# A change to a kernel

A Trainium2 kernel in raw Bass for eight cores. Each change is traced through the code before it is run; then its result is given, and at the end why.

## The inputs

From the reference program:

~~~python
D_MODEL = 1024
BATCH = 4
SEQ = 8192
DEPTH = 1
DEC_BATCH = 32
DEC_SEQ = 4
PAST_LEN = 16384
D_MIX = D_MODEL
D_LRU = D_MIX // 2
N_LRU_BLOCKS = 8
LRU_BLOCK = D_LRU // N_LRU_BLOCKS
CONV_WIDTH = 4
LRU_C = 8.0
D_ATTN = D_MIX - D_LRU
N_HEADS = 8
HEAD_DIM = D_ATTN // N_HEADS
DILATED_PATTERNS = ((128, 1), (512, 4), (2048, 16))
MAX_WINDOW = max(w for w, _ in DILATED_PATTERNS)
Q_BLOCK = 128
D_FF = -(-8 * D_MODEL // (3 * 256)) * 256
D_IN = 2 * D_LRU + 3 * D_ATTN
RMS_EPS = 1e-6
def setup_inputs(seed: int = 0) -> dict:
    key = jax.random.key(seed)
    ks = jax.random.split(key, 24)
    f32 = jnp.float32
    w_buf = min(MAX_WINDOW, PAST_LEN)
    nrm = lambda k, shape, s: jax.random.normal(k, shape, f32) * s
    u_a = jax.random.uniform(ks[10], (DEPTH, D_LRU), f32, minval=0.9, maxval=0.999)
    a_base = u_a ** (1.0 / LRU_C)
    lam = jnp.log(a_base) - jnp.log1p(-a_base)
    return {
        'x_prompt': nrm(ks[0], (BATCH, SEQ, D_MODEL), 1.0),
        'x_sample': nrm(ks[1], (DEC_BATCH, DEC_SEQ, D_MODEL), 1.0),
        'state_conv': nrm(ks[2], (DEPTH, DEC_BATCH, CONV_WIDTH - 1, D_LRU), 1.0),
        'state_lru': nrm(ks[3], (DEPTH, DEC_BATCH, D_LRU), 0.5),
        'cache_k': nrm(ks[4], (DEPTH, DEC_BATCH, w_buf, N_HEADS, HEAD_DIM), 1.0),
        'cache_v': nrm(ks[5], (DEPTH, DEC_BATCH, w_buf, N_HEADS, HEAD_DIM), 1.0),
        'norm_mix': 1.0 + nrm(ks[6], (DEPTH, D_MODEL), 0.01),
        'w_in': nrm(ks[7], (DEPTH, D_MODEL, D_IN), D_MODEL ** -0.5),
        'conv_w': nrm(ks[8], (DEPTH, CONV_WIDTH, D_LRU), CONV_WIDTH ** -0.5),
        'conv_b': nrm(ks[9], (DEPTH, D_LRU), 0.01),
        'lru_w_a': nrm(ks[11], (DEPTH, N_LRU_BLOCKS, LRU_BLOCK, LRU_BLOCK), LRU_BLOCK ** -0.5),
        'lru_b_a': nrm(ks[12], (DEPTH, D_LRU), 0.01),
        'lru_w_x': nrm(ks[13], (DEPTH, N_LRU_BLOCKS, LRU_BLOCK, LRU_BLOCK), LRU_BLOCK ** -0.5),
        'lru_b_x': nrm(ks[14], (DEPTH, D_LRU), 0.01),
        'lru_lambda': lam,
        'out_norm_lru': 1.0 + nrm(ks[15], (DEPTH, D_LRU), 0.01),
        'out_norm_attn': 1.0 + nrm(ks[16], (DEPTH, D_ATTN), 0.01),
        'w_out': nrm(ks[17], (DEPTH, D_MIX, D_MODEL), D_MIX ** -0.5),
        'norm_ffn': 1.0 + nrm(ks[18], (DEPTH, D_MODEL), 0.01),
        'w_gate': nrm(ks[19], (DEPTH, D_MODEL, D_FF), D_MODEL ** -0.5),
        'w_up': nrm(ks[20], (DEPTH, D_MODEL, D_FF), D_MODEL ** -0.5),
        'w_down': nrm(ks[21], (DEPTH, D_FF, D_MODEL), D_FF ** -0.5),
        'norm_final': 1.0 + nrm(ks[22], (D_MODEL,), 0.01),
    }
~~~

## The kernel

This version passes the check below. Parts that the changes do not touch are left out, as marked.

~~~python
from contextlib import ExitStack
import numpy as np
import ml_dtypes
import concourse.bass as bass
import concourse.mybir as mybir
from concourse.bass_utils import run_bass_kernel_spmd
F32 = mybir.dt.float32
BF16 = mybir.dt.bfloat16
AF = mybir.ActivationFunctionType
ALU = mybir.AluOpType
D = 1024
DL = 512
NH = 8
DH = 64
DFF = 2816
NFF = 22
DIN = 2560
TOK = 4096
SUB = 512
HALO = 4096
KVH = 2048
EPS = 1e-6
VW = NH * 65
VR = 4 * 192
SMP = 16
RING = 8
STEP = 88
UNITS = 7
NU = 4 * UNITS
TILES1 = [(0, 0), (1, 0), (1, 1), (2, 1), (2, 2), (3, 2), (3, 3), (4, 3)]
PIECES = [("kv", kc) for kc in range(8)] + [("gq", kc) for kc in range(8)] + [("wo", kc) for kc in range(8)]
# ... lines 32 to 34 left out
    def __init__(self, sem, step, known):
        self.sem = sem
        self.step = step
        self.known = known
        self.seen = {}
    def on(self, *event):
        assert event not in self.seen, event
        self.seen[event] = self.step * (len(self.seen) + 1)
        return self.sem, self.step
    def at(self, *event):
        return self.sem, (1 if self.known is None else self.known[event])
# ... lines 46 to 84 left out
def groups(n):
    out = [("u", c) for c in range(4)]
    if n >= 8:
        out += [("g", c) for c in range(4)] + [("q", c) for c in range(4)]
    if n >= 4:
        out += [("k", c) for c in range(4)]
        if n >= 12:
            out += [("w", blk) for blk in range(1 if n == SMP else 4)]
        out += [("v", blk) for blk in range(1 if n == SMP else 4)]
    if n == SMP:
        out += [("s", q) for q in range(4)]
    return out
def emit(nc, known):
    def din(name, shape, dt=F32):
        return nc.dram_tensor(name, list(shape), dt, kind="ExternalInput").ap()
    def dout(name, shape, dt=F32):
        return nc.dram_tensor(name, list(shape), dt, kind="ExternalOutput").ap()
    def dscr(name, shape, dt=BF16):
        return nc.dram_tensor(name, list(shape), dt, kind="Internal").ap()
    xs = din("xs", [HALO + TOK, D])
    flag = din("flag", [128, 1])
    validc = din("validc", [128, 48])
    x_smp = din("x_smp", [16, D])
# ... lines 108 to 133 left out
    o_y = dout("o_y", [TOK, D])
    o_ys = dout("o_ys", [16, D])
# ... lines 136 to 150 left out
    def sig(name, step=1):
        sigs[name] = Sig(st.enter_context(nc.semaphore(name)), step, known and known[name])
        return sigs[name]
    def slots(name, n):
        return [sig("%s_%d" % (name, i), 16) for i in range(n)]
    with st:
        def sb(name, shape, dt=F32):
            return st.enter_context(nc.sbuf_tensor(name, list(shape), dt))
        psum = st.enter_context(nc.psum_tensor("psum", [128, 4096], F32))
        def bank(b, n=1):
            return psum[:, b * 512:(b + n) * 512]
        def bankb(b):
            return psum[:, b * 512:(b + 1) * 512].bitcast(BF16)
# ... lines 164 to 202 left out
        def view(mem, off, shape, dt=F32):
            n = int(np.prod(shape[1:]))
            size = 4 if dt == F32 else 2
            v = mem[:, off // 2:(off + n * size) // 2]
            if dt == F32:
                v = v.bitcast(F32)
            if len(shape) == 3:
                v = v.rearrange("p (a b) -> p a b", b=shape[2])
            elif len(shape) == 4:
                v = v.rearrange("p (a b c) -> p a b c", b=shape[2], c=shape[3])
            return v
        mem_g = sb("mem_g", [128, 47104 // 2], BF16)
        x1 = view(mem_g, 0, [128, 4, D])
# ... lines 216 to 218 left out
        E = [view(mem_g, 38912 + 2048 * i, [128, 1024], BF16) for i in range(3)]
        c_xnb = [view(mem_g, 16384 + 2048 * (1 + i), [128, D], BF16) for i in range(2)]
        xres = [view(mem_g, 16384 + 6144 + 4096 * i, [128, D]) for i in range(2)]
        y_st = [view(mem_g, 16384 + 14336 + 4096 * i, [128, D]) for i in range(2)]
# ... lines 223 to 282 left out
        xres_in = slots("xres_in", 2)
        y_out = slots("y_out", 2)
# ... lines 285 to 293 left out
        pe_proj, act_proj, dve_proj = sig("pe_proj"), sig("act_proj"), sig("dve_proj")
# ... lines 295 to 297 left out
        pe_mix, act_mix, pool_mix, dve_mix = sig("pe_mix"), sig("act_mix"), sig("pool_mix"), sig("dve_mix")
        pe_ffn, act_ffn, pool_ffn, dve_ffn = sig("pe_ffn"), sig("act_ffn"), sig("pool_ffn"), sig("dve_ffn")
        pe_smp, act_smp, dve_smp = sig("pe_smp"), sig("act_smp"), sig("dve_smp")
        block = st.enter_context(nc.Block())
        def tokens(n):
            return (16, 1, 16) if n == SMP else (128, 4, SUB)
        def P(n):
            return 4 * (n % 2)
        def Q(n):
            return 4 - 4 * (n % 2)
        def u_of(n):
            return u_odd if n < 8 and n % 2 else u_main
        def tmp_of(n, c):
            return halo_t[c] if n < 8 else u_main[:, c, 3:3 + SUB]
        def xslot(n, blk):
            return blk % 2 if n <= 8 else 0
        def window(kind, j):
            return j % 2 + (2 if kind == "v" else 0)
        def gbank(n, i):
            return i % 2 if n < 8 else P(n) + i % 2
        def evac_by_act(n, kind):
            return kind in "ugs" or (kind == "v" and n != SMP) or (kind == "k" and n < 8)
        def tile_is(i):
            n, k = 8 + i // STEP, i % STEP
            return 0 <= i and k < 86 and not (n == SMP and k < 20)
        def tile_used(i):
            n, k = 8 + i // STEP, i % STEP
            if k < 12:
                return pe_proj.at(n + 1, "ugq"[k // 4], k % 4)
            if k < 16:
                return pe_proj.at(n + 1, "k", k - 12) if n + 1 < 12 else pe_proj.at(n + 1, "w", 0 if n + 1 == SMP else 3)
            if k < 20:
                return pe_proj.at(n + 1, "s", 3) if n + 1 == SMP else pe_proj.at(n + 1, "v", 3)
            if k < 64:
                return pe_ffn.at(n, "gu"[k % 2], (k - 20) // 2)
            return pe_ffn.at(n, "d", k - 64)
        def slot_of(n, k):
            return (STEP * (n - 8) + k) % RING
        def arrived(n, k):
            return ring_in[slot_of(n, k)].at(n, k)
        def sp_setup(sp):
            def one(out, in_):
                sp.dma_start(out=out, in_=in_).then_inc(*const_in.on(len(const_in.seen)))
            def few(out, in_):
                sp.dma_start(out=out, in_=in_, allow_slow_non_contiguous=True).then_inc(*const_in.on(len(const_in.seen)))
# ... lines 343 to 365 left out
            for w, src in enumerate((lru_w_a, lru_w_x)):
                for c in range(4):
                    sp.dma_start(out=bdst[w][0:64, c, 0:64], in_=src[2 * c]).then_inc(*bd_in[w].on(c, 0))
                    sp.dma_start(out=bdst[w][64:128, c, 64:128], in_=src[2 * c + 1]).then_inc(*bd_in[w].on(c, 1))
        def sp_x(sp, n, blk):
            bs, nb, NT = tokens(n)
# ... lines 372 to 387 left out
            src = x_smp[0:16, :] if n == SMP else xs[n * SUB + blk * 128:n * SUB + (blk + 1) * 128, :]
            sp.dma_start(out=xa[b][0:bs], in_=src).then_inc(*xa_in[b].on(n, blk))
        def sp_V(sp, n):
            for i in range(4):
                sp.wait_ge(*v_out[i].at(n))
            if n == 4:
                sp.wait_ge(*pool_w.at(NP1 - 1))
            if n >= 9:
                sp.wait_ge(*pe_att.at(n - 1, "pv", NU - 1))
            row = (n - 4) * SUB
            sp.dma_start(out=Vr[:, n % 5, :], in_=Vscr[row:row + SUB, :].rearrange("(p r) c -> p (r c)", r=4)).then_inc(*vr_in[n % 5].on(n))
        def sp_tile(sp, n, k):
            i = STEP * (n - 8) + k
            was = i - RING
            while was >= 0 and not tile_is(was):
                was -= RING
            if was >= 0:
                sp.wait_ge(*tile_used(was))
            if k < 20:
                src = wi_s[k]
            elif k < 64:
                src = (wu_s if k % 2 else wg_s)[(k - 20) // 2]
            else:
                src = wd_s[(k - 64) // 11, (k - 64) % 11]
            out = ring[:, slot_of(n, k), :, :] if k < 64 else ring[:, slot_of(n, k), :, :].rearrange("p a b -> p (a b)").rearrange("p (a b) -> p a b", b=512)
            sp.dma_start(out=out, in_=src).then_inc(*ring_in[slot_of(n, k)].on(n, k))
        def sp_res(sp, n, blk):
            bs, nb, NT = tokens(n)
            if blk >= 2:
                sp.wait_ge(*dve_mix.at(n, "x1", blk - 2, 1, 0))
            elif n == 8:
                sp.wait_ge(*pe_proj.at(8, "v", 3))
            else:
                sp.wait_ge(*pe_ffn.at(n - 1, "d", 21))
            src = x_smp[0:16, :] if n == SMP else xs[n * SUB + blk:(n + 1) * SUB:4, :]
            sp.dma_start(out=xres[blk % 2][0:bs], in_=src).then_inc(*xres_in[blk % 2].on(n, blk))
        def sp_y(sp, n, blk):
            bs, nb, NT = tokens(n)
            dst = o_ys[0:16, :] if n == SMP else o_y[(n - 8) * SUB + blk:(n - 7) * SUB:4, :]
            sp.wait_ge(*dve_ffn.at(n, "y", blk))
            sp.dma_start(out=dst, in_=y_st[blk % 2][0:bs]).then_inc(*y_out[blk % 2].on(n, blk))
        def sp_AC(sp, n):
            if n < SMP:
                for k in range(20):
                    sp_tile(sp, n, k)
                    if k == 7:
                        sp_res(sp, n, 0)
                        sp_res(sp, n, 1)
                    if n > 8 and k in (8, 9, 11, 13):
                        sp_y(sp, n - 1, (8, 9, 11, 13).index(k))
                    if k == 10:
                        sp_res(sp, n, 2)
                    if k == 12:
                        sp_res(sp, n, 3)
            else:
                sp_res(sp, n, 0)
                for blk in range(4):
                    sp_y(sp, n - 1, blk)
        def sp_GU(sp, n):
            if n == 7:
                for blk in range(4):
                    sp_x(sp, 9, blk)
                sp_V(sp, 7)
                sp_V(sp, 8)
                return
            if n == 8:
                for b in range(2):
                    sp.wait_ge(*cvb_out[b].at(len(PIECES) - 2 + b))
            for f in range(NFF):
                sp_tile(sp, n, 20 + 2 * f)
                sp_tile(sp, n, 21 + 2 * f)
                if f in (4, 10, 14, 18) and n + 2 <= SMP:
                    blk = (4, 10, 14, 18).index(f)
                    if blk < tokens(n + 2)[1]:
                        sp_x(sp, n + 2, blk)
                if f == 7 and n + 1 < SMP:
                    sp_V(sp, n + 1)
        def sp_DB(sp, n):
            if n == 7:
                return
            if n == 8:
                sp.wait_ge(*wd_out.at(NFF - 1))
            for k in range(64, 86):
                sp_tile(sp, n, k)
        @block.sync
        def sync_program(sp):
# ... lines 474 to 482 left out
                    sp_x(sp, n + 2, 0)
                    sp_x(sp, n + 2, 1)
                if n >= 5:
                    sp_V(sp, n - 1)
                if n == 5:
                    sp.wait_ge(*dve_setup.at("u", 6))
                    sp.wait_ge(*act_setup.at("u", 7))
                    sp.wait_ge(*pool_w.at(15))
                    for k in range(20):
                        sp.dma_start(out=wi_s[k], in_=wres[:, k, :, :]).then_inc(*wi_out.on(k))
            sp_GU(sp, 7)
            sp_DB(sp, 7)
            sp.wait_ge(*wi_out.at(19))
            for b in range(2):
                sp.wait_ge(*pool_w.at(len(PIECES) - 3 + b))
                sp.wait_ge(*cvb_out[b].at(len(PIECES) - 2 + b))
            sp.wait_ge(*pool_w.at(len(PIECES) - 1))
            for n in range(8, SMP + 1):
                sp_AC(sp, n)
                sp_GU(sp, n)
                sp_DB(sp, n)
            sp_y(sp, SMP, 0)
            sp.wait_ge(*dve_smp.at("o2"))
            sp.dma_start(out=o_lrus[:, :], in_=o2[0:4]).then_inc(*lru_out.on(0))
            sp.wait_ge(*dve_smp.at("o4"))
            sp.dma_start(out=o_lrup[:, :], in_=o4[0:1]).then_inc(*lru_out.on(1))
            sp.wait_ge(*lru_out.at(1))
            sp.wait_ge(*conv_out.at(1))
            sp.wait_ge(*y_out[0].at(SMP, 0))
            sp.wait_ge(*y_out[1].at(15, 3))
            sp.wait_ge(*f_out[0].at(SMP, "w", 0))
            sp.wait_ge(*f_out[2].at(SMP, "v", 0))
            for kind in "wv":
                sp.wait_ge(*f_out[window(kind, 3)].at(15, kind, 3))
        def tbank(n, blk):
            return 6 + blk % 2 if n <= 8 else Q(n) + 2
        def pe_T(pe, n, blk):
            bs, nb, NT = tokens(n)
            pe.wait_ge(*dve_norm.at(n, "xnb", blk))
            if n <= 8:
                if blk >= 2:
                    pe.wait_ge(*dve_norm.at(n, "xnT", blk - 2))
                elif n > 0:
# ... lines 526 to 530 left out
            elif n > 9:
                pe.wait_ge(*dve_mix.at(n - 2, "x2T", 3))
            pv = bankb(tbank(n, blk))
            for kc in range(8):
                m = pe.transpose(pv[:, kc * 128:kc * 128 + bs], xnb[blk % 2][0:bs, kc * 128:(kc + 1) * 128], ident_b[0:bs, 0:bs])
            m.then_inc(*pe_xT.on(n, blk))
        def pe_groups(pe, n, first, end):
            bs, nb, NT = tokens(n)
            every = groups(n)
            for i in range(first, min(end, len(every))):
# ... lines 541 to 543 left out
                if i == 0:
                    pe.wait_ge(*dve_norm.at(n, "xnT", nb - 1))
                if i >= deep:
                    was, wj = every[i - deep]
# ... lines 548 to 578 left out
                else:
# ... lines 580 to 583 left out
                    for kc in range(8):
                        m = pe.matmul(bank(pb)[:, 0:NT], lhsT=w[:, k0, kc, :], rhs=xnT[:, kc, 0:NT], start=(kc == 0), stop=(kc == 7))
                m.then_inc(*pe_proj.on(n, kind, j))
        def gate_bank(n, c, x):
            return (2 + 2 * (c % 2) if n < 8 else P(n)) + x
        def pe_gate(pe, n, c):
            src = s_ucb[:, c, :] if n == SMP else ucb[c % 2]
            NT = tokens(n)[2]
# ... lines 592 to 601 left out
            else:
                for was, wj in groups(n)[-2:]:
                    (pe.wait_ge(*act_proj.at(n, was, wj)) if evac_by_act(n, was) else pe.wait_ge(*dve_proj.at(n, was, wj)))
                    if was == "v" and 12 <= n < SMP:
                        pe.wait_ge(*dve_proj.at(n, was, wj))
            pe.matmul(bank(gate_bank(n, c, 0))[:, 0:NT], lhsT=Wa_bd[:, c, :], rhs=src, start=True, stop=True).then_inc(*pe_gates.on(n, "a", c))
            pe.matmul(bank(gate_bank(n, c, 1))[:, 0:NT], lhsT=Wx_bd[:, c, :], rhs=src, start=True, stop=True).then_inc(*pe_gates.on(n, "x", c))
        def pe_scores(pe, n, g):
            c, u = g // UNITS, g % UNITS
            b0 = P(n - 1)
            if g == 0:
                pe.wait_ge(*dve_proj.at(n, "k", 3))
                if n > 8:
                    pe.wait_ge(*dve_ffn.at(n - 1, "h", NFF - 1))
            else:
                pe.wait_ge(*act_att.at(n, "exp", g - 1))
# ... lines 618 to 657 left out
        def pe_ssq(pe, n):
            bs, nb, NT = tokens(n)
            sq = bank(Q(n) + 3)
            pe.wait_ge(*pool_sq.at(n, "l", 3))
            pe.wait_ge(*pool_sq.at(n, "a", 3))
            for blk in range(nb):
                ts = slice(blk * bs, (blk + 1) * bs)
                for z, src in ((0, ysl), (1, ysa)):
                    for c in range(4):
                        m = pe.matmul(sq[0:bs, 2 * blk + z:2 * blk + z + 1], lhsT=src[:, c, ts], rhs=ones_b[:, 0:1], start=(blk == 0 and z == 0 and c == 0),
                                      stop=(blk == nb - 1 and z == 1 and c == 3), skip_group_check=True)
            m.then_inc(*pe_mix.on(n, "ssq"))
        def pe_out(pe, n, blk):
            bs, nb, NT = tokens(n)
            ts = slice(blk * bs, (blk + 1) * bs)
            if blk == 0:
# ... lines 674 to 682 left out
                else:
                    pe.wait_ge(*dve_ffn.at(n - 1, "add", 1, 3))
            for h in range(2):
                if blk > 0:
                    pe.wait_ge(*dve_mix.at(n, "x1", blk - 1, h, 1))
                for z, y in ((0, ylru), (1, yatt)):
                    for c in range(4):
                        m = pe.matmul(bank(P(n) + 2 * h + z)[0:bs, :], lhsT=y[:, c, ts], rhs=w_out_bf[:, 4 * z + c, h * 512:(h + 1) * 512], start=(c == 0), stop=(c == 3))
                    m.then_inc(*pe_mix.on(n, "out", blk, h, z))
        def pe_T2(pe, n, blk):
            bs, nb, NT = tokens(n)
            pv = bankb(Q(n) + 2)
            pe.wait_ge(*dve_mix.at(n, "xnb", blk))
            if blk > 0:
                pe.wait_ge(*dve_mix.at(n, "x2T", blk - 1))
            for kc in range(8):
                m = pe.transpose(pv[:, kc * 128:kc * 128 + bs], c_xnb[blk % 2][0:bs, kc * 128:(kc + 1) * 128], ident_b[0:bs, 0:bs])
            m.then_inc(*pe_mix.on(n, "xT", blk))
# ... lines 701 to 723 left out
        def pe_GU(pe, n):
            NT = tokens(n)[2]
            if n >= 8:
                pe.wait_ge(*dve_mix.at(n, "x2T", tokens(n)[1] - 1))
            for f in range(NFF):
                if n >= 8:
                    b0 = P(n) + 2 * (f % 2)
                    for w, wait in (("g", act_ffn), ("u", dve_ffn)):
                        k = 20 + 2 * f + (w == "u")
                        pe.wait_ge(*arrived(n, k))
                        if f >= 2:
                            (pe.wait_ge(*act_ffn.at(n, "sg", f - 2)) if w == "g" else pe.wait_ge(*dve_ffn.at(n, "h", f - 2)))
                        for kc in range(8):
                            m = pe.matmul(bank(b0 + (w == "u"))[:, 0:NT], lhsT=ring[:, slot_of(n, k), kc, :], rhs=xn2T[:, kc, 0:NT], start=(kc == 0), stop=(kc == 7))
                        m.then_inc(*pe_ffn.on(n, w, f))
                if f in (3, 5, 7, 9) and n + 1 <= SMP:
                    pe_gate(pe, n + 1, (f - 3) // 2)
                if f in (8, 12, 16, 20) and n + 2 <= SMP and (f - 8) // 4 < tokens(n + 2)[1]:
                    pe_T(pe, n + 2, (f - 8) // 4)
        def pe_down(pe, n, j):
# ... lines 744 to 748 left out
            if p == 0:
                pe.wait_ge(*dve_ffn.at(n, "h", f))
            if j == 0 and n + 1 <= SMP:
                pe.wait_ge(*dve_gates.at(n + 1, "w", 3))
# ... lines 753 to 755 left out
            for blk in range(nb):
                if j == NFF:
                    pe.wait_ge(*dve_ffn.at(n, "add", 0, blk))
                m = pe.matmul(bank(Q(n) + blk)[0:bs, :], lhsT=hmid[:, f, blk * bs:(blk + 1) * bs], rhs=wd[:, (f % 2) * 512:(f % 2 + 1) * 512],
                              start=(f == 0), stop=(f == NFF - 1))
            if f % 2 == 1:
                m.then_inc(*pe_ffn.on(n, "d", i))
        def lead(g):
            return 12 + 4 * (g // UNITS) + (20 * (g - g // UNITS) + 23) // 24
# ... lines 765 to 797 left out
        def pe_smp_keys(pe, q):
            for j in range(8):
                pe.wait_ge(*ck_in[j].at(q))
                if j > 0:
                    pe.wait_ge(*act_smp.at(q, "kT", j - 1))
                elif q > 0:
                    pe.wait_ge(*act_smp.at(q - 1, "kT", 7))
                else:
                    pe.wait_ge(*dve_ffn.at(15, "h", NFF - 1))
                for c in range(4):
                    m = pe.transpose(bank(6)[:, c * 128:(c + 1) * 128], kc_f[:, j, c * 128:(c + 1) * 128], ident_f[:])
                m.then_inc(*pe_smp.on(q, "kT", j))
# ... lines 810 to 928 left out
        def act_ucb(act, n, c):
            act.wait_ge(*dve_gates.at(n, "conv", c))
            if n == SMP:
                act.activation(out=s_ucb[:, c, :], in_=s_uc[:, c, :], func=AF.Copy).then_inc(*act_gates.on(n, "ucb", c))
                return
            if c >= 2:
                act.wait_ge(*pe_gates.at(n, "x", c - 2))
            elif 0 < n <= 8:
                act.wait_ge(*pe_gates.at(n - 1, "x", c + 2))
            elif n > 8:
                act.wait_ge(*dve_att.at(n - 1, "y", 3, 1))
            act.activation(out=ucb[c % 2], in_=wu[:, c, :], func=AF.Copy).then_inc(*act_gates.on(n, "ucb", c))
        def act_tanh(act, n, c):
            NT = tokens(n)[2]
            za, zx = bank(gate_bank(n, c, 0))[:, 0:NT], bank(gate_bank(n, c, 1))[:, 0:NT]
            th = s_rr[:, c, :] if n == SMP else thr[:, c, :]
            act.wait_ge(*pe_gates.at(n, "a", c))
            if 0 < n < SMP:
                act.wait_ge(*dve_gates.at(n - 1, "scan", c))
            act.activation(out=th, in_=za, func=AF.Tanh, bias=b_a[:, c:c + 1], scale=0.5).then_inc(*act_gates.on(n, "r", c))
            act.wait_ge(*pe_gates.at(n, "x", c))
            act.activation(out=zx, in_=zx, func=AF.Tanh, bias=b_x[:, c:c + 1], scale=0.5).then_inc(*act_gates.on(n, "i", c))
        def act_decay(act, n, c):
            a = s_rr[:, c, :] if n == SMP else thr[:, c, :]
            t = s_tmp[:, c, :] if n == SMP else tmp_of(n, c)
            act.wait_ge(*act_gates.at(n, "r", c))
            act.activation(out=a, in_=a, func=AF.Exp, scale=cvec[:, c:c + 1], bias=cvec[:, c:c + 1]).then_inc(*act_gates.on(n, "a", c))
            act.wait_ge(*act_gates.at(n, "a", c))
            if 0 < n < 8:
                act.wait_ge(*dve_gates.at(n - 1, "bx", c))
            elif 8 <= n < SMP:
                act.wait_ge(*dve_gates.at(n, "carry"))
            act.activation(out=t, in_=a, func=AF.Square).then_inc(*act_gates.on(n, "sq", c))
        def act_root(act, n, c):
            t = s_tmp[:, c, :] if n == SMP else tmp_of(n, c)
            act.wait_ge(*act_gates.at(n, "sq", c))
            act.activation(out=t, in_=t, func=AF.Sqrt, scale=-0.25, bias=quarter_t[:, 0:1]).then_inc(*act_gates.on(n, "root", c))
        def act_halo(act, n):
            have = groups(n)
            def out_of(*which):
                act_groups(act, n, [g for g in which if g in have])
# ... lines 970 to 1000 left out
        def act_out_y(act, n, blk):
            bs, nb, NT = tokens(n)
            act.wait_ge(*dve_ffn.at(n, "add", 1, blk))
            if blk >= 2:
                act.wait_ge(*y_out[blk % 2].at(n, blk - 2))
            act.activation(out=y_st[blk % 2][0:bs], in_=x1[0:bs, blk, :], func=AF.Square, accum_out=ssq_y[0:bs, blk:blk + 1]).then_inc(*act_ffn.on(n, "ssq", blk))
        def act_sq_m(act, n, blk):
            bs, nb, NT = tokens(n)
            act.wait_ge(*dve_mix.at(n, "x1", blk, 1, 1))
            if blk >= 2:
                act.wait_ge(*pe_mix.at(n, "xT", blk - 2))
            act.activation(out=c_xnb[blk % 2][0:bs], in_=x1[0:bs, blk, :], func=AF.Square, accum_out=ssq_m[0:bs, blk:blk + 1]).then_inc(*act_mix.on(n, "ssq", blk))
        def act_AC(act, n):
            if n == SMP:
# ... lines 1015 to 1040 left out
        def act_GU(act, n):
            NT = tokens(n)[2]
            act.preload_act_table_set("silu_and_others")
            for f in range(NFF):
                if n >= 8:
                    act.wait_ge(*pe_ffn.at(n, "g", f))
                    if f >= 2:
                        act.wait_ge(*dve_ffn.at(n, "h", f - 2))
                    act.activation(out=sg[f % 2][:, 0:NT], in_=bank(P(n) + 2 * (f % 2))[:, 0:NT], func=AF.Silu).then_inc(*act_ffn.on(n, "sg", f))
                if n + 1 <= SMP:
# ... lines 1051 to 1056 left out
        def act_heads(act, n, c):
            act.wait_ge(*pe_att.at(n, "pv", UNITS * c + 6))
            if c >= 2:
                act.wait_ge(*dve_att.at(n, "y", c - 2, 1))
            for e in range(2):
                act.activation(out=rden[c % 2][e * 64:e * 64 + 64, :], in_=bank(P(n - 1) + 2 + e)[64 - e * 64:128 - e * 64, :], func=AF.Ln).then_inc(*act_att.on(n, "ln", c, e))
            act.wait_ge(*act_att.at(n, "ln", c, 1))
            act.activation(out=rden[c % 2], in_=rden[c % 2], func=AF.Exp, scale=-1.0).then_inc(*act_att.on(n, "rden", c))
# ... lines 1065 to 1087 left out
        def act_cache(act, q):
            for j in range(8):
                act.wait_ge(*pe_smp.at(q, "kT", j))
                if q > 0:
                    act.wait_ge(*pe_smp.at(q - 1, "qk"))
                act.activation(out=KTc[:, j, :, :], in_=bank(6).rearrange("p (c k) -> p c k", k=128), func=AF.Copy).then_inc(*act_smp.on(q, "kT", j))
            for par in range(2):
                act.wait_ge(*pe_smp.at(q, "qk"))
                if q > 0:
                    act.wait_ge(*pe_smp.at(q - 1, "pv"))
                act.activation(out=Es[:, par * 144:(par + 1) * 144], in_=bank(4 + par)[:, 0:144], func=AF.Exp, scale=0.125).then_inc(*act_smp.on(q, "E", par))
# ... lines 1099 to 1128 left out
        def dve_xnb(dve, n, blk):
            bs, nb, NT = tokens(n)
            dve.wait_ge(*pool_rstd.at(n, "r", blk))
            dve.tensor_scalar(out=xnb[blk % 2][0:bs], in0=xa[xslot(n, blk)][0:bs], scalar1=rstd_x[0:bs, blk:blk + 1], scalar2=None, op0=ALU.mult).then_inc(*dve_norm.on(n, "xnb", blk))
        def dve_xnT(dve, n, blk):
            bs, nb, NT = tokens(n)
            dve.wait_ge(*pe_xT.at(n, blk))
            if blk == 0 and n > 0:
                last = groups(n - 1)[-1]
                dve.wait_ge(*pe_proj.at(n - 1, *last))
            dve.tensor_copy(out=xnT[:, :, blk * bs:(blk + 1) * bs],
                            in_=bankb(tbank(n, blk)).rearrange("p (k t) -> p k t", t=128)[:, :, 0:bs]).then_inc(*dve_norm.on(n, "xnT", blk))
        def dve_groups(dve, n, kinds):
            bs, nb, NT = tokens(n)
            every = groups(n)
            for i, (kind, j) in enumerate(every):
# ... lines 1145 to 1147 left out
                if kind == "q":
                    dve.wait_ge(*pe_proj.at(n, kind, j))
                    if n == SMP:
                        dve.tensor_copy(out=qT[:, j, 0:NT], in_=bank(pb)[:, 0:NT]).then_inc(*dve_proj.on(n, kind, j))
# ... lines 1152 to 1154 left out
                elif kind == "k" and not evac_by_act(n, kind):
                    dve.wait_ge(*pe_proj.at(n, kind, j))
                    if n == SMP:
                        dve.tensor_copy(out=kT_s[:, j, :], in_=bank(pb)[:, 0:NT]).then_inc(*dve_proj.on(n, kind, j))
# ... lines 1159 to 1167 left out
                if kind in "vw" and n >= 12:
                    fb = window(kind, j)
                    (dve.wait_ge(*act_proj.at(n, kind, j)) if kind == "v" and n != SMP else dve.wait_ge(*pe_proj.at(n, kind, j)))
                    if j > 1:
                        dve.wait_ge(*f_out[fb].at(n, kind, j - 2))
# ... lines 1173 to 1197 left out
        def dve_carry(dve, n):
            dve.wait_ge(*dve_gates.at(n, "conv", 3))
            dve.tensor_copy(out=u_of(n + 1)[:, :, 0:3], in_=u_of(n)[:, :, SUB:SUB + 3]).then_inc(*dve_gates.on(n, "carry"))
        def dve_w(dve, n, c):
            NT = tokens(n)[2]
            w = s_uc[:, c, :] if n == SMP else wu[:, c, :]
            dve.wait_ge(*act_gates.at(n, "i", c))
            dve.scalar_tensor_tensor(out=w, in0=bank(gate_bank(n, c, 1))[:, 0:NT], scalar=1.0, in1=w, op0=ALU.add, op1=ALU.mult).then_inc(*dve_gates.on(n, "w", c))
# ... lines 1206 to 1246 left out
        def dve_add(dve, n, p):
            bs, nb, NT = tokens(n)
            dve.wait_ge(*pe_ffn.at(n, "d", 11 * p + 10))
            for blk in range(nb):
                xh = x1[0:bs, blk, p * 512:(p + 1) * 512]
                dve.tensor_tensor(out=xh, in0=bank(Q(n) + blk)[0:bs, :], in1=xh, op=ALU.add).then_inc(*dve_ffn.on(n, "add", p, blk))
        def dve_y(dve, n, blk):
            bs, nb, NT = tokens(n)
            dve.wait_ge(*pool_ffn.at(n, "r", blk))
            dve.scalar_tensor_tensor(out=y_st[blk % 2][0:bs], in0=x1[0:bs, blk, :], scalar=rstd_y[0:bs, blk:blk + 1], in1=gfin[0:bs],
                                     op0=ALU.mult, op1=ALU.mult).then_inc(*dve_ffn.on(n, "y", blk))
        def dve_ms(dve, n):
            bs, nb, NT = tokens(n)
            dve.wait_ge(*pe_mix.at(n, "ssq"))
            if n > 8:
                dve.wait_ge(*dve_mix.at(n - 1, "x1", 3, 1, 1))
            dve.tensor_scalar(out=ms_mix[0:bs, 0:2 * nb], in0=bank(Q(n) + 3)[0:bs, 0:2 * nb], scalar1=1.0 / DL, scalar2=EPS, op0=ALU.mult, op1=ALU.add).then_inc(*dve_mix.on(n, "ms"))
        def dve_x1(dve, n, blk):
            bs, nb, NT = tokens(n)
            if blk == 0:
                dve.wait_ge(*pool_mix.at(n, "r2"))
            if n > 8 and blk < 4:
                dve.wait_ge(*dve_ffn.at(n - 1, "y", blk if n < SMP else 3))
            dve.wait_ge(*xres_in[blk % 2].at(n, blk))
            for h in range(2):
                hs = slice(h * 512, (h + 1) * 512)
                dve.wait_ge(*pe_mix.at(n, "out", blk, h, 0))
                dve.scalar_tensor_tensor(out=x1[0:bs, blk, hs], in0=bank(P(n) + 2 * h)[0:bs, :], scalar=rstd_mix[0:bs, 2 * blk:2 * blk + 1], in1=xres[blk % 2][0:bs, hs],
                                         op0=ALU.mult, op1=ALU.add).then_inc(*dve_mix.on(n, "x1", blk, h, 0))
                dve.wait_ge(*pe_mix.at(n, "out", blk, h, 1))
                dve.wait_ge(*dve_mix.at(n, "x1", blk, h, 0))
                dve.scalar_tensor_tensor(out=x1[0:bs, blk, hs], in0=bank(P(n) + 2 * h + 1)[0:bs, :], scalar=rstd_mix[0:bs, 2 * blk + 1:2 * blk + 2], in1=x1[0:bs, blk, hs],
                                         op0=ALU.mult, op1=ALU.add).then_inc(*dve_mix.on(n, "x1", blk, h, 1))
        def dve_xnb2(dve, n, blk):
            bs, nb, NT = tokens(n)
            dve.wait_ge(*pool_mix.at(n, "r3", blk))
            dve.tensor_scalar(out=c_xnb[blk % 2][0:bs], in0=x1[0:bs, blk, :], scalar1=rstd_m[0:bs, blk:blk + 1], scalar2=None, op0=ALU.mult).then_inc(*dve_mix.on(n, "xnb", blk))
        def dve_x2T(dve, n, blk):
            bs, nb, NT = tokens(n)
            dve.wait_ge(*pe_mix.at(n, "xT", blk))
            dve.tensor_copy(out=xn2T[:, :, blk * bs:(blk + 1) * bs],
                            in_=bankb(Q(n) + 2).rearrange("p (k t) -> p k t", t=128)[:, :, 0:bs]).then_inc(*dve_mix.on(n, "x2T", blk))
        def dve_AC(dve, n):
            if n > 8:
# ... lines 1291 to 1309 left out
            if old:
                dve_y(dve, n - 1, 2)
            dve_xnb2(dve, n, 1)
            dve_x1(dve, n, 2)
            dve_x2T(dve, n, 1)
            if old:
                dve_y(dve, n - 1, 3)
            dve_xnb2(dve, n, 2)
            dve_x1(dve, n, 3)
            dve_groups(dve, m, [("q", 0), ("q", 1)])
            dve_xnb2(dve, n, 3)
            dve_x2T(dve, n, 2)
            dve_groups(dve, m, [("q", 2), ("q", 3), ("k", 0)])
            dve_x2T(dve, n, 3)
            dve_groups(dve, m, [g for g in groups(m) if g[0] in "kwv" and g != ("k", 0)])
        def dve_GU(dve, n):
            NT = tokens(n)[2]
            for f in range(NFF):
                if n >= 8:
                    b0 = P(n) + 2 * (f % 2)
                    dve.wait_ge(*act_ffn.at(n, "sg", f))
                    dve.wait_ge(*pe_ffn.at(n, "u", f))
                    dve.tensor_tensor(out=hmid[:, f, 0:NT], in0=sg[f % 2][:, 0:NT], in1=bank(b0 + 1)[:, 0:NT], op=ALU.mult).then_inc(*dve_ffn.on(n, "h", f))
                if n + 1 <= SMP:
                    if f in (4, 6, 8, 10):
                        dve_w(dve, n + 1, (f - 4) // 2)
                    if f in (0, 2, 4, 6):
                        dve_conv(dve, n + 1, f // 2)
                    if f == 7 and n + 1 < SMP:
                        dve_carry(dve, n + 1)
                if n + 2 <= SMP:
                    if f in (6, 10, 14, 18) and (f - 6) // 4 < tokens(n + 2)[1]:
                        dve_xnb(dve, n + 2, (f - 6) // 4)
                    if f in (9, 13, 17, 21) and (f - 9) // 4 < tokens(n + 2)[1]:
                        dve_xnT(dve, n + 2, (f - 9) // 4)
        def dve_heads(dve, n, c):
            dve.wait_ge(*act_att.at(n, "rden", c))
            for e in range(2):
                po = slice(e * 64, e * 64 + 64)
                dve.tensor_tensor(out=yatt[po, c, :], in0=bank(P(n - 1) + 2 + e)[po, :], in1=rden[c % 2][po, :], op=ALU.mult).then_inc(*dve_att.on(n, "y", c, e))
        def dve_mask(dve, n, g):
            u = g % UNITS
            dve.wait_ge(*act_att.at(n, "exp", g))
# ... lines 1353 to 1402 left out
        def dve_smp_end(dve):
            dve.wait_ge(*pe_smp.at(3, "pv"))
            dve.reciprocal(out=s_rz[64:65, 0:128], in_=bank(7)[64:65, 0:128]).then_inc(*dve_smp.on("rz"))
            dve.tensor_copy(out=s_otmp[0:64, 0:128], in_=bank(7)[0:64, 0:128]).then_inc(*dve_smp.on("o"))
            dve.wait_ge(*dve_smp.at("o"))
            dve.wait_ge(*pe_smp.at("one"))
            for h in range(NH):
                c, po = h // 2, (h % 2) * 64
                dve.tensor_tensor(out=yatt[po:po + 64, c, 0:16].rearrange("p (s q) -> p s q", q=4),
                                  in0=s_otmp[0:64, 0:128].rearrange("p (s h q) -> p s h q", h=8, q=4)[:, :, h, :],
                                  in1=bank(4)[0:64, 0:128].rearrange("p (s h q) -> p s h q", h=8, q=4)[:, :, h, :], op=ALU.mult).then_inc(*dve_smp.on("head", h))
# ... lines 1414 to 1460 left out
        def pool_x(pool, n, blk):
            bs = tokens(n)[0]
            pool.wait_ge(*act_ssq.at(n, "ssq", blk))
            if n > 0 and blk == 0:
                pool.wait_ge(*dve_norm.at(n - 1, "xnb", 3))
            r = rstd_x[0:bs, blk:blk + 1]
            pool.tensor_scalar(out=r, in0=ssq_x[0:bs, blk:blk + 1], scalar1=1.0 / D, scalar2=EPS, op0=ALU.mult, op1=ALU.add).then_inc(*pool_rstd.on(n, "ms", blk))
            pool.wait_ge(*pool_rstd.at(n, "ms", blk))
            pool.tensor_tensor(out=r, in0=r, in1=mhalf[0:bs, 0:1], op=ALU.pow).then_inc(*pool_rstd.on(n, "r", blk))
        def pool_y(pool, n, blk):
            bs = tokens(n)[0]
            r = rstd_y[0:bs, blk:blk + 1]
            pool.wait_ge(*act_ffn.at(n, "ssq", blk))
            pool.tensor_scalar(out=r, in0=ssq_y[0:bs, blk:blk + 1], scalar1=1.0 / D, scalar2=EPS, op0=ALU.mult, op1=ALU.add).then_inc(*pool_ffn.on(n, "ms", blk))
            pool.wait_ge(*pool_ffn.at(n, "ms", blk))
            pool.tensor_tensor(out=r, in0=r, in1=mhalf[0:bs, 0:1], op=ALU.pow).then_inc(*pool_ffn.on(n, "r", blk))
        def pool_m(pool, n, blk):
            bs = tokens(n)[0]
            r = rstd_m[0:bs, blk:blk + 1]
            pool.wait_ge(*act_mix.at(n, "ssq", blk))
            pool.tensor_scalar(out=r, in0=ssq_m[0:bs, blk:blk + 1], scalar1=1.0 / D, scalar2=EPS, op0=ALU.mult, op1=ALU.add).then_inc(*pool_mix.on(n, "ms", blk))
            pool.wait_ge(*pool_mix.at(n, "ms", blk))
            pool.tensor_tensor(out=r, in0=r, in1=mhalf[0:bs, 0:1], op=ALU.pow).then_inc(*pool_mix.on(n, "r3", blk))
        def pool_load(pool, i):
# ... lines 1485 to 1489 left out
            if i < NP1:
                if i >= 3:
                    pool.wait_ge(*pool_w.at(i - 3))
                src = {"kv": w_in[rows, 1536:2560], "gq": w_in[rows, 512:1536], "wo": w_out[rows, :]}[p[0]]
                pool.dma_start(out=wst[i % 3], in_=src).then_inc(*wst_in[i % 3].on(i))
            else:
                if i >= NP1 + 3:
# ... lines 1497 to 1502 left out
        def pool_piece(pool, i):
# ... lines 1504 to 1507 left out
            if i < NP1:
# ... lines 1509 to 1512 left out
                else:
                    k0 = 12 if p[0] == "kv" else 4
                    out, gain = wres[:, k0:k0 + 8, kc, :], g_mix[:, kc:kc + 1]
                    src = wst[i % 3].rearrange("p (c d) -> p c d", c=8)
                pool.tensor_scalar(out=out, in0=src, scalar1=gain, scalar2=1.0, op0=ALU.mult, op1=ALU.mult).then_inc(*pool_w.on(i))
            else:
                t = p[2]
# ... lines 1520 to 1525 left out
                pool.wait_ge(*pool_w.at(i))
                pool.dma_start(out=(wg_s if p[0] == "g" else wu_s)[8 * t:8 * t + cn // 128, :, kc, :].rearrange("f p n -> p f n"),
                               in_=cv_b[b][:, 0:cn].rearrange("p (f n) -> p f n", n=128)).then_inc(*cvb_out[b].on(i))
            pool_load(pool, i + 3)
        def pool_stores(pool, n):
            bs, nb, NT = tokens(n)
            for (kind, j) in groups(n):
                if kind in "vw" and n >= 12:
                    fb = window(kind, j)
                    if n == SMP:
                        dst = (o_vnew if kind == "v" else o_knew)[0:16, :]
                    else:
                        row = (n - 12) * SUB + j * bs
                        dst = (o_vwin if kind == "v" else o_kwin)[row:row + bs, :]
                    pool.wait_ge(*dve_proj.at(n, kind, j))
                    pool.dma_start(out=dst, in_=f32st[fb][0:bs]).then_inc(*f_out[fb].on(n, kind, j))
                if kind == "v" and n != SMP:
                    row = (n - 4) * SUB + j * 128
                    pool.wait_ge(*act_proj.at(n, "v", j))
                    pool.wait_ge(*dve_proj.at(n, "valid", j))
                    pool.dma_start(out=Vscr[row:row + 128, :], in_=V1[:, (4 * n + j) % 5, :]).then_inc(*v_out[j].on(n))
        def pool_AC(pool, n):
            if n == SMP:
                for blk in range(4):
                    pool_y(pool, n - 1, blk)
            elif n > 8:
                pool_y(pool, n - 1, 0)
            pool.wait_ge(*dve_mix.at(n, "ms"))
            pool.tensor_tensor(out=rstd_mix[:, 0:2 * tokens(n)[1]], in0=ms_mix[:, 0:2 * tokens(n)[1]], in1=mhalf[:, 0:2 * tokens(n)[1]], op=ALU.pow).then_inc(*pool_mix.on(n, "r2"))
            if n == SMP:
                pool_m(pool, n, 0)
                return
            for blk in range(4):
                if n > 8 and blk < 3:
                    pool_y(pool, n - 1, blk + 1)
                pool_m(pool, n, blk)
            if n + 1 == SMP:
                pool_cache(pool, 0)
            pool_stores(pool, n + 1)
        def pool_GU(pool, n):
            if n + 2 <= SMP:
                for blk in range(tokens(n + 2)[1]):
                    pool_x(pool, n + 2, blk)
        def pool_DB(pool, n):
            m = n + 1
            if m > SMP:
                return
            NT = tokens(m)[2]
            if m < 15:
                pool.wait_ge(*pe_xT.at(m + 1, 3))
            elif m == 15:
                pool.wait_ge(*pe_xT.at(SMP, 0))
            else:
                pool.wait_ge(*f_out[0].at(SMP, "w", 0))
                pool.wait_ge(*f_out[2].at(SMP, "v", 0))
            for c in range(4):
                pool.wait_ge(*dve_gates.at(m, "ylru", c))
                pool.tensor_tensor(out=ysl[:, c, 0:NT], in0=ylru[:, c, 0:NT], in1=ylru[:, c, 0:NT], op=ALU.mult).then_inc(*pool_sq.on(m, "l", c))
            if m == SMP:
                for q in range(1, 4):
                    pool_cache(pool, q)
                pool.wait_ge(*dve_smp.at("head", 7))
            for c in range(4):
                if m < SMP:
                    pool.wait_ge(*dve_att.at(m, "y", c, 1))
                pool.tensor_tensor(out=ysa[:, c, 0:NT], in0=yatt[:, c, 0:NT], in1=yatt[:, c, 0:NT], op=ALU.mult).then_inc(*pool_sq.on(m, "a", c))
        def pool_cache(pool, q):
            if q == 0:
                pool.wait_ge(*pe_att.at(15, "pv", NU - 1))
                for i in range(4):
                    pool.wait_ge(*v_out[i].at(15))
                pool.memset(vcs, 1.0).then_inc(*pool_w.on("ones v"))
                pool.memset(vN, 1.0).then_inc(*pool_w.on("ones"))
            for b in range(4):
                for (j, rows) in ((b, slice(1536 + 128 * b, 1536 + 128 * (b + 1))), (4 + b, slice(b, 2048, 16))):
                    if q > 0:
                        pool.wait_ge(*pe_smp.at(q - 1, "kT", j))
                        pool.wait_ge(*dve_smp.at(q - 1, "vc", j))
                    pool.dma_start(out=kc_f[:, j, :], in_=ck[q, rows, :]).then_inc(*ck_in[j].on(q))
                    pool.dma_start(out=vc_f[:, j, :], in_=cv[q, rows, :]).then_inc(*cvv_in[j].on(q))
        @block.gpsimd
        def pool_program(pool):
# ... lines 1608 to 1628 left out
                            pool.dma_start(out=wd_s[:, f // 2, :, f % 2, :].rearrange("h p n -> p h n"),
                                           in_=w_down[f * 128:(f + 1) * 128, :].rearrange("p (h n) -> p h n", h=2)).then_inc(*wd_out.on(f))
                        if n >= 4:
                            pool_stores(pool, n)
                        if n < 7:
                            pool_x(pool, n + 2, 0)
                            pool_x(pool, n + 2, 1)
                    for _ in range(3 if n < 4 else 2):
                        pool_piece(pool, i)
                        i += 1
            pool_stores(pool, 8)
            while i < len(PIECES):
                pool_piece(pool, i)
                i += 1
            pool_GU(pool, 7)
            pool_DB(pool, 7)
            for n in range(8, SMP + 1):
                pool_AC(pool, n)
                pool_GU(pool, n)
                pool_DB(pool, n)
            pool_y(pool, SMP, 0)
            pool.wait_ge(*act_smp.at("o1"))
            pool.dma_start(out=o_convs[:, :], in_=o1[0:12]).then_inc(*conv_out.on(0))
            pool.wait_ge(*act_smp.at("o3"))
            pool.dma_start(out=o_convp[:, :], in_=o3[0:3]).then_inc(*conv_out.on(1))
    return {name: s.seen for name, s in sigs.items()}
def build_nc():
    counts = emit(bass.Bass("TRN2", target_bir_lowering=False), None)
    nc = bass.Bass("TRN2", target_bir_lowering=False)
    emit(nc, counts)
    return nc
_NC_CACHE = {}
def kernel(**inputs):
    f32 = np.float32
    inp = {k: np.asarray(v) for k, v in inputs.items()}
    xp = inp["x_prompt"].astype(f32, copy=False)
    consts = _consts()
    if "nc" not in _NC_CACHE:
        _NC_CACHE["nc"] = build_nc()
    nc = _NC_CACHE["nc"]
    in_maps = []
    for c in range(8):
        b, half = c // 2, c % 2
        xs = np.zeros((HALO + TOK, D), f32)
# ... lines 1673 to 1697 left out
    R = res.results
# ... lines 1699 to 1725 left out
~~~

## The check

Each version is built for the chip and then run in the instruction-level simulator with its race detector on. The run must end, and the outputs must be finite and agree with the reference within bounds. A version can fail by a data race, a semaphore race, a deadlock, NaN or inf, wrong values, a read of memory that it has not written, or a refusal by the build. The simulator fills memory that was never written with NaN and refuses most reads of bytes that still belong to an earlier tile.

## Change 1, to the kernel above

~~~diff
--- before.py
+++ after.py
@@ -411,38 +411,10 @@
                 src = wd_s[(k - 64) // 11, (k - 64) % 11]
             out = ring[:, slot_of(n, k), :, :] if k < 64 else ring[:, slot_of(n, k), :, :].rearrange("p a b -> p (a b)").rearrange("p (a b) -> p a b", b=512)
             sp.dma_start(out=out, in_=src).then_inc(*ring_in[slot_of(n, k)].on(n, k))
-        def sp_res(sp, n, blk):
-            bs, nb, NT = tokens(n)
-            if blk >= 2:
-                sp.wait_ge(*dve_mix.at(n, "x1", blk - 2, 1, 0))
-            elif n == 8:
-                sp.wait_ge(*pe_proj.at(8, "v", 3))
-            else:
-                sp.wait_ge(*pe_ffn.at(n - 1, "d", 21))
-            src = x_smp[0:16, :] if n == SMP else xs[n * SUB + blk:(n + 1) * SUB:4, :]
-            sp.dma_start(out=xres[blk % 2][0:bs], in_=src).then_inc(*xres_in[blk % 2].on(n, blk))
-        def sp_y(sp, n, blk):
-            bs, nb, NT = tokens(n)
-            dst = o_ys[0:16, :] if n == SMP else o_y[(n - 8) * SUB + blk:(n - 7) * SUB:4, :]
-            sp.wait_ge(*dve_ffn.at(n, "y", blk))
-            sp.dma_start(out=dst, in_=y_st[blk % 2][0:bs]).then_inc(*y_out[blk % 2].on(n, blk))
         def sp_AC(sp, n):
             if n < SMP:
                 for k in range(20):
                     sp_tile(sp, n, k)
-                    if k == 7:
-                        sp_res(sp, n, 0)
-                        sp_res(sp, n, 1)
-                    if n > 8 and k in (8, 9, 11, 13):
-                        sp_y(sp, n - 1, (8, 9, 11, 13).index(k))
-                    if k == 10:
-                        sp_res(sp, n, 2)
-                    if k == 12:
-                        sp_res(sp, n, 3)
-            else:
-                sp_res(sp, n, 0)
-                for blk in range(4):
-                    sp_y(sp, n - 1, blk)
         def sp_GU(sp, n):
             if n == 7:
                 for blk in range(4):
@@ -501,7 +473,6 @@
                 sp_AC(sp, n)
                 sp_GU(sp, n)
                 sp_DB(sp, n)
-            sp_y(sp, SMP, 0)
             sp.wait_ge(*dve_smp.at("o2"))
             sp.dma_start(out=o_lrus[:, :], in_=o2[0:4]).then_inc(*lru_out.on(0))
             sp.wait_ge(*dve_smp.at("o4"))
@@ -1544,20 +1515,45 @@
                     pool.wait_ge(*act_proj.at(n, "v", j))
                     pool.wait_ge(*dve_proj.at(n, "valid", j))
                     pool.dma_start(out=Vscr[row:row + 128, :], in_=V1[:, (4 * n + j) % 5, :]).then_inc(*v_out[j].on(n))
+        def pool_res(pool, n, blk):
+            bs, nb, NT = tokens(n)
+            if blk >= 2:
+                pool.wait_ge(*dve_mix.at(n, "x1", blk - 2, 1, 0))
+            elif n == 8:
+                pool.wait_ge(*pe_proj.at(8, "v", 3))
+            else:
+                pool.wait_ge(*pe_ffn.at(n - 1, "d", 21))
+            src = x_smp[0:16, :] if n == SMP else xs[n * SUB + blk:(n + 1) * SUB:4, :]
+            pool.dma_start(out=xres[blk % 2][0:bs], in_=src).then_inc(*xres_in[blk % 2].on(n, blk))
+        def pool_out(pool, n, blk):
+            bs, nb, NT = tokens(n)
+            dst = o_ys[0:16, :] if n == SMP else o_y[(n - 8) * SUB + blk:(n - 7) * SUB:4, :]
+            pool.wait_ge(*dve_ffn.at(n, "y", blk))
+            pool.dma_start(out=dst, in_=y_st[blk % 2][0:bs]).then_inc(*y_out[blk % 2].on(n, blk))
         def pool_AC(pool, n):
             if n == SMP:
+                pool_res(pool, n, 0)
                 for blk in range(4):
                     pool_y(pool, n - 1, blk)
-            elif n > 8:
-                pool_y(pool, n - 1, 0)
+                for blk in range(4):
+                    pool_out(pool, n - 1, blk)
+            else:
+                pool_res(pool, n, 0)
+                pool_res(pool, n, 1)
+                if n > 8:
+                    pool_y(pool, n - 1, 0)
             pool.wait_ge(*dve_mix.at(n, "ms"))
             pool.tensor_tensor(out=rstd_mix[:, 0:2 * tokens(n)[1]], in0=ms_mix[:, 0:2 * tokens(n)[1]], in1=mhalf[:, 0:2 * tokens(n)[1]], op=ALU.pow).then_inc(*pool_mix.on(n, "r2"))
             if n == SMP:
                 pool_m(pool, n, 0)
                 return
             for blk in range(4):
-                if n > 8 and blk < 3:
-                    pool_y(pool, n - 1, blk + 1)
+                if n > 8:
+                    pool_out(pool, n - 1, blk)
+                    if blk < 3:
+                        pool_y(pool, n - 1, blk + 1)
+                if blk < 2:
+                    pool_res(pool, n, blk + 2)
                 pool_m(pool, n, blk)
             if n + 1 == SMP:
                 pool_cache(pool, 0)
@@ -1647,6 +1643,7 @@
                 pool_GU(pool, n)
                 pool_DB(pool, n)
             pool_y(pool, SMP, 0)
+            pool_out(pool, SMP, 0)
             pool.wait_ge(*act_smp.at("o1"))
             pool.dma_start(out=o_convs[:, :], in_=o1[0:12]).then_inc(*conv_out.on(0))
             pool.wait_ge(*act_smp.at("o3"))
~~~

### Trace

1. The hunks in order.
   - Hunk 1 removes `sp_res` and `sp_y` from the SP program, with their calls in `sp_AC`. They touch `xres[0..1]`, `y_st[0..1]`, `xres_in[0..1]` and `y_out[0..1]`. The waits that leave SP are on `dve_mix` "x1", `pe_proj(8,"v",3)`, `pe_ffn` "d" 21 and `dve_ffn` "y".
   - Hunk 2 removes the closing `sp_y(sp, SMP, 0)`.
   - Hunk 3 adds `pool_res` and `pool_out` with the same waits, sources and destinations, and places them in `pool_AC` for the prompt tiles and for `SMP`.
   - Hunk 4 adds `pool_out(pool, SMP, 0)` after the last `pool_y`.

2. Legality of the moved DMAs. They go between DRAM and SBUF, with fp32 on both sides, no transpose and no PSUM. The Trainium skill's DMA page allows plain copies from the GpSimd queue and says that DMAs from any issuing engine run on the same 16 engines. This closes.

3. Counts of the semaphores. `Sig.on` numbers events in emission order. For `xres_in[0]` the new order is (8,0), (8,2), (9,0), and so on to (16,0), as before. For `y_out[0]` it is (8,0)=16, (8,2)=32, up to (15,0)=240, (15,2)=256 and (16,0)=272. Each name is still emitted once, and every `at` finds it.

4. Does a second load into an `xres` slot overlap its reader? `pool_res(n,2)` waits for `dve_mix.at(n, "x1", 0, 1, 0)`, the last x1 instruction of block 0 that reads `xres[0]`; the following z=1 instruction takes `in1=x1`. For the next tile, the wait on `pe_ffn.at(n - 1, "d", 21)` comes after all the mixing of n-1. The waits moved with the DMA, so the order of each load after its slot's reader is unchanged.

5. SP after the removal. `sp_tile` keeps its own `tile_used(was)` wait: for n=9, k=8 the predecessor is k=0 of the same n, so it waits for `pe_proj.at(10, "u", 0)`. Ring reuse does not rest on the removed waits. `sp_V` has its own waits as well. `sp_x` is partly left out, so its waits are not judged.

6. `pool_AC(8)`, the first trip. `pool_res(8,0)` and `pool_res(8,1)` wait for `pe_proj(8,"v",3)`. There is no `pool_y`. Then "ms" of 8 is awaited and "r2" is issued. In the loop, blk 0 issues `pool_res(8,2)` after x1 of block 0, which needs r2 and `xres_in[0]` of (8,0), both already given. Next is `pool_m(8,0)`. Blk 1 does the same for slot 1. Blocks 2 and 3 run `pool_m` alone; x1 of blocks 2 and 3 needs loads already issued. No cycle appears.

7. `pool_AC(12)`, a middle trip. The Pool order is res 0, res 1, y 0, ms, r2, then out(11,0), y(11,1), res(12,2), m 0; out(11,1), y(11,2), res(12,3), m 1; out(11,2), y(11,3), m 2; out(11,3), m 3.
   Does `pool_y` of block 2 wait on something behind it? `pool_y(11,2)` waits for `act_ffn.at(11, "ssq", 2)`. `act_out_y(11,2)` has `if blk >= 2: act.wait_ge(*y_out[blk % 2].at(n, blk - 2))`, that is `y_out[0]` of (11,0). The DMA that raises it is `pool_out(11,0)`, already issued ahead of `pool_y(11,2)`. Block 3 needs `y_out[1]` of (11,1), issued by `pool_out(11,1)` ahead of `pool_y(11,3)`. In the prompt loop each store precedes the dependent statistic, so this pair closes.

8. DVE for the same trip. The printed part of `dve_AC` begins y 2, xnb2 1, x1 2, x2T 1, y 3, xnb2 2, x1 3. `pool_out(11,2)` waits for y 2, whose factor is from `pool_y(11,2)`, already done. `pool_out(11,3)` comes after m 2, and y 3 stands after x1 2, whose load `pool_res(12,2)` was issued in blk 0. The lines of `dve_AC` before these, and `act_AC`, are partly left out, so the position of `act_out_y(11,3)` against `act_sq_m(12,0)` is not shown. No verdict is drawn from that.

9. `pool_AC(16)`, the last trip, where the branch for `n == SMP` is different. It reads `pool_res(pool, n, 0)`, then `for blk in range(4): pool_y(pool, n - 1, blk)`, then `for blk in range(4): pool_out(pool, n - 1, blk)`. With n-1 = 15 the Pool order is res(16,0), y 0, y 1, y 2, y 3, out 0, out 1, out 2, out 3.
   `pool_res(16,0)` waits for `pe_ffn.at(15, "d", 21)`, which does not need this branch. `pool_y(15,0)` and `pool_y(15,1)` wait for ssq 0 and 1, and `act_out_y` for those blocks waits only for `dve_ffn` "add".
   `pool_y(15,2)` does `pool.wait_ge(*act_ffn.at(n, "ssq", blk))` for (15,"ssq",2).

10. What raises (15,"ssq",2)? The printed producer is the activation in `act_out_y(15,2)`, and `Sig.on` asserts that an event is raised at one place. Before that activation, ACT waits for `y_out[0].at(15, 0)`, value 240. The earlier stores on that semaphore reach 224: seven tiles 8 to 14, two stores of 16 each.
    The missing 16 come only from `pool_out(15,0)`, which stands behind `pool_y(15,2)` and `pool_y(15,3)` in the Pool program. Pool waits on ACT, ACT waits on a DMA that Pool has not issued, and a wait on Pool's own stream keeps later instructions from issuing.

11. Did the earlier version have that cycle? There SP issued `for blk in range(4): sp_y(sp, n - 1, blk)` on its own stream, so `sp_y(15,0)` could go as soon as DVE raised (15,"y",0), while Pool sat in `pool_y(15,2)`. The move to Pool removes that independence. No other queue now increments `y_out[0]`, so nothing outside can break the wait.

12. The remaining place is the tail: `pool_y(SMP,0)` followed by `pool_out(SMP,0)`, whose wait (16,"y",0) comes from DVE after the factor is made. In isolation that order is sound, but Pool does not reach it. SP's closing waits, such as `y_out[1].at(15, 3)`, would also stay unmet.

13. Weighing. The cycle of steps 9 and 10 does not depend on timing: every schedule reaches `pool_y(15,2)` with `y_out[0]` at most at 224. The waits of the prompt loop close by the interleaving in step 7, and no bytes are seen to lose an ordering. The forecast is a hang at the sample tile: Pool in `pool_y(15,2)`, ACT in `act_out_y(15,2)`, and the other engines held behind them.

Verdict before the run: it deadlocks (chance of passing: 3 in 100).

### Result

The version failed with a data race.

~~~text
RaceCondition: Single-core race (core 0)
WRITE(mem_g) without proper synchronization with prior op READ(mem_g) that updates y_out_0 to 224, but this WRITE only waited on y_out_0 >= 208. The prior op is SDMA packets on SWDGE queue 0 (qPoolDynamic) engines 0,1,2,3,4,5,6,7,8,9,10,11,12,13,14,15 (#300 on engine 0).
Prior Instruction I-26342 :  PL DMACopy out=[dt.float32@o_y_set+3147776:[[4096, 128], [1, 1024]]] in=[dt.float32@mem_g_set+7680:[[11776, 128], [1, 1024]]] queue=qPoolDynamic mode=Copy oob_is_err=True cce_op=AluOpType.bypass single_packet=False ant_dge_precooked=False  update:S[y_out_0]+=16
Current Instruction I-24525 : DVE TensorTensor out=[dt.bfloat16@mem_g_set+15360:[[23552, 128], [1, 512]]] in=[dt.float32@mem_q_set+2048:[[4096, 128], [1, 512]], dt.float32@psum_set+2560:[[4096, 128], [1, 512]]] op=AluOpType.mult  update:S[dve_ffn]++1
~~~

## Trying a fix

The read is `pool_out(14, 2)`: offset 3147776 is row 3074, source byte 30720 is `y_st[0]`, count 224. The write is `hmid` of tile 15, f=14, at byte 30720 (likely base 16384), whose DVE knows only 208. On SP, that store preceded ring loads on the same engines. A later packet's write follows an earlier one's read, so `ring_in`, PE and "h" ordered the bytes. Moving `sp_y` to Pool cut this. Up to tile 14, `sp_V(n + 1)` waits for later Pool stores; tiles 15 and 16 have no such wait. DVE must wait before f=14 for `y_st[0]` and before f=18 for `y_st[1]`, where reuse begins. The `SMP` cycle of steps 9 and 10 remains behind this race, so stores and statistics need interleaving there too.

~~~diff
--- before.py
+++ after.py
@@ -1299,4 +1299,7 @@
                 if n >= 8:
                     b0 = P(n) + 2 * (f % 2)
+                    if n > 8 and f in (14, 18):
+                        yb = (f - 14) // 4
+                        dve.wait_ge(*y_out[yb].at(n - 1, 2 + yb))
                     dve.wait_ge(*act_ffn.at(n, "sg", f))
                     dve.wait_ge(*pe_ffn.at(n, "u", f))
@@ -1536,5 +1539,4 @@
                 for blk in range(4):
                     pool_y(pool, n - 1, blk)
-                for blk in range(4):
                     pool_out(pool, n - 1, blk)
             else:
~~~

DVE now waits for 224 before tile 15 reuses `y_st[0]`, and likewise for slot 1 and tile 16. Pool issues these stores before `pool_m(n, 3)`, or before `pool_m(16, 0)`, on which the feed-forward part depends, so the waits close. The next increment follows DVE's later "y", after the wait. Interleaving issues `pool_out(15, 0)` before `pool_y(15, 2)`. The risk is another ordering that rested on SP's queue, or a left-out sample order; neither is visible. Chance of passing: 86 in 100.

The patched version passed the check.

The run confirms a version free of reported races and of the hang; it was not run on a chip. The patch cures the race: each wait stands directly before the first `hmid` slice over its `y_st` slot. The interleaved loop removes the later cycle, but neither hunk was run alone. The loads and stores stay on Pool. From tile 9 on, DVE does not write the f=14 or f=18 slice while the previous tile's last store from that slot is unfinished. The base of `hmid` was a guess at a left-out line, marked likely.

## Why change 1 failed

The rule comes from the Trainium skill's DMA page: a DMA's completion semaphore, or an order derived from it, shows that its bytes are free. Within one ring a later packet's write also comes after an earlier packet's read, and before the change the weight tiles behind `sp_y` on SP's queue gave that order to PE and DVE.

The second fault has its own rule: a queue must not wait for an event that needs a DMA standing behind that wait in the same program. The `SMP` branch broke it, and the prompt loop kept it.

A chip is exposed too: a late store could send `hmid` bytes to `o_y` (not run).

The trace in hindsight. Step 13 is where it fails: "no bytes are seen to lose an ordering". Step 4 checked only `xres`. Step 5 checked SP's own waits, but not what SP's queue order gave other engines. No step asked who overwrites `y_st` after the moved store.

The printed views place `y_st` at 30720 to 38911, between 16384 and `E`. `act_out_y` waits only for `y_out` of `blk - 2` in the same tile, so the stores of blocks 2 and 3 have no printed `y_out` wait before the next FFN. `f == 7 and n + 1 < SMP` shows that tile 15 lacks the indirect order.

Steps 9 to 11 found a second fault that follows from the printed lines. It lies later than the race, so the failing run never showed it, and the patched version does not have this cycle. Step 13's forecast of the hang as the failure to be seen was wrong.

To carry over. When a store moves to another issuing queue, list every later writer of its source bytes, overlaid buffers included, and check whether the old queue's order with later loads was what held that writer back, down to the last tile where a guard drops out.
